# A change to a kernel

A Trainium2 kernel in raw Bass. Each change is traced through the code before it is run; then its result is given, and at the end why.

## The inputs

From the reference program:

~~~python
D_MODEL = 1024
BATCH = 1
SEQ = 256
DEPTH = 1
CHUNK = 64
N_META = 16
Q_BLOCK = 128
EPS = 1e-6
GLA_HEADS = 4
GLA_DK = 64
GLA_DV = 128
GLA_GATE_RANK = 16
GLA_TAU = 16.0
GLA_QK = GLA_HEADS * GLA_DK
GLA_VW = GLA_HEADS * GLA_DV
MLA_HEADS = 4
MLA_Q_RANK = 256
MLA_KV_RANK = 128
MLA_NOPE = 128
MLA_ROPE = 64
MLA_V = 128
MLA_OUT = MLA_HEADS * MLA_V
ROPE_BASE = 10000.0
D_MIX = GLA_VW + MLA_OUT
IN_WIDTHS = (GLA_QK, GLA_QK, GLA_VW, GLA_VW, GLA_GATE_RANK, MLA_Q_RANK, MLA_KV_RANK, MLA_ROPE)
D_IN = sum(IN_WIDTHS)
N_GROUPS = 8
EXPERTS_PER_GROUP = 8
N_EXPERTS = N_GROUPS * EXPERTS_PER_GROUP
TOP_K = 2
D_EXPERT = 512
MOE_BLOCK = 128
DEPTH_2 = 2
N_MEM = 256
N_MIXERS = 2
D_MIX_2 = D_MODEL
XA_HEADS = 4
XA_HEAD_DIM = D_MODEL // 16
D_XA = XA_HEADS * XA_HEAD_DIM
D_TOK = D_MIX_2 - D_XA
CONV_WIDTH = 3
ML_HEADS = 4
ML_HEAD_DIM = D_TOK // ML_HEADS
ML_CHUNK = 64
QK_CONV_WIDTH = 4
D_FF = 256 * int(math.ceil(8 * D_MODEL / 3 / 256))
LN_EPS = 1e-5
def setup_inputs(seed=0):
    out = dict(first_inputs(seed))
    for name, value in second_inputs(seed + 1).items():
        if name != "x":
            out[name + "_2"] = value
    return out
def setup_inputs(seed=0):
    import zlib
    import numpy as np
    out = dict(_drawn_inputs(seed))
    spreads = {}
    factors = {'gla_out_norm': 17.936,
     'mla_q_norm': 5.203,
     'mla_kv_norm': 6.314,
     'router_group_b': 33.719,
     'router_expert_b': 21.985,
     'head_norm_g_2': 29.938,
     'gla_b_a': 3.688,
     'ffn_norm': 7.242}
    for name, (base, spread) in spreads.items():
        noise = np.random.default_rng([zlib.crc32(name.encode()), seed]).standard_normal(out[name].shape)
        drawn = base * np.exp(spread * noise) if base else spread * noise
        out[name] = __import__('jax').numpy.asarray(drawn.astype(out[name].dtype))
    for name, factor in factors.items():
        out[name] = (out[name] * factor).astype(out[name].dtype)
    return out
~~~

## The kernel

This version passes the check below. Parts that the changes do not touch are left out, as marked.

~~~python
import numpy as np
from contextlib import ExitStack
import concourse.bass as bass
from concourse import mybir
F32 = mybir.dt.float32
I32 = mybir.dt.int32
ALU = mybir.AluOpType
ACT = mybir.ActivationFunctionType
AX = mybir.AxisListType
P = 128
D = 1024
KD = D // P
S = 256
TT = S // P
META = 16
L = S + META
# ... lines 17 to 22 left out
RANK, TAU = 16, 16.0
# ... lines 24 to 28 left out
NG, EG, NE, DE = 8, 8, 64, 512
SLOT = 32
FAR = 65536.0
QUAD = P // SLOT
# ... lines 33 to 36 left out
OVER_QUADS = -(-OVER_BLOCKS // QUAD)
OVER_AT = QUADS // 2
SLOTS = 8
XCHUNKS = 3 * NE
XH, XD = 4, 64
NM = 256
# ... lines 43 to 45 left out
FC = 256
NFC = FF // FC
# ... lines 48 to 67 left out
def rep(ap, n):
    return ap.unsqueeze(1).broadcast_to([ap.shape[0], n, ap.shape[1]])
# ... lines 70 to 74 left out
def counts(*names):
    return {name: n + 1 for n, name in enumerate(names)}
SCALE = float(NOPE + ROPE) ** -0.5
N_PARAMS = 22
WARM = 12
# ... lines 80 to 93 stand in the diff
        sem = K.sem
        self.ld = {n: sem("f_ld_" + n) for n in ("x0", "x1", "meta", "small", "params", "a", "lat", "k", "q", "v", "r", "out", "mem", "kv")}
        self.made, self.shown, self.masked = sem("f_made"), sem("f_shown"), sem("f_masked")
        self.turned, self.proj, self.gla, self.mla, self.mem, self.route = (
            sem("f_" + n) for n in ("turned", "proj", "gla", "mla", "mem", "route"))
        self.a_norm, self.a_proj, self.a_gla, self.a_mla, self.a_mem, self.a_route = (
            sem("f_a_" + n) for n in ("norm", "proj", "gla", "mla", "mem", "route"))
        self.v_u, self.v_ut, self.v_gla, self.v_mla, self.v_route = (sem("f_v_" + n) for n in ("u", "ut", "gla", "mla", "route"))
    def sync(self, sp):
        K, M, Y, ld, dram = self.K, self.M, self.Y, self.ld, self.dram
        w_in = dram["w_in"][0].rearrange("(k p) n -> p k n", p=P)
        wqb = dram["mla_w_qb"][0].rearrange("(k p) (h n) -> k p h n", p=P, h=MH)
        def params(dst, src):
            sp.dma_start(dst, src).then_inc(ld["params"], 16)
        for t in range(TT):
            sp.dma_start(K.h[:, t, :], dram["x"][0, t * P:(t + 1) * P, :]).then_inc(ld[f"x{t}"], 16)
        sp.dma_start(M.Wa[:, :, 0:ROPE], w_in[:, :, C_KR:C_KR + ROPE]).then_inc(ld["a"], 16)
        sp.dma_start(M.Wa[:, :, ROPE:ROPE + RANK], w_in[:, :, C_A:C_A + RANK]).then_inc(ld["a"], 16)
        sp.dma_start(M.Wlat[:, :, :], w_in[:, :, C_QL:C_QL + QR + KVR]).then_inc(ld["lat"], 16)
        sp.dma_start(M.Wk[:, :, :], w_in[:, :, C_K:C_K + GH * DK]).then_inc(ld["k"], 16)
        sp.dma_start(M.Wq[:, :, :], w_in[:, :, C_Q:C_Q + GH * DK]).then_inc(ld["q"], 16)
        sp.dma_start(M.Wv[:, :, :], w_in[:, :, C_V:C_V + GH * DV]).then_inc(ld["v"], 16)
# ... lines 116 to 126 left out
        sp.dma_start(M.Wr[:, :, :], w_in[:, :, C_R:C_R + GH * DV]).then_inc(ld["r"], 16)
        params(M.wr[:, :, 0:NG], dram["router_group_w"][0].rearrange("(p k) n -> p k n", k=KD))
        params(M.wr[:, :, NG:NG + NE], dram["router_expert_w"][0].rearrange("(p k) n -> p k n", k=KD))
        params(M.br[:, 0:NG], dram["router_group_b"][0].partition_broadcast(P))
        params(M.br[:, NG:NG + NE], dram["router_expert_b"][0].partition_broadcast(P))
        params(M.fng[:, :], dram["ffn_norm"][0].rearrange("(p k) -> p k", k=KD))
        sp.wait_ge(self.turned, 4)
        sp.dma_start(Y.mem[:, :, :], dram["mem_2"][0].rearrange("(t p) d -> p t d", p=P)).then_inc(ld["mem"], 16)
        sp.dma_start(K.wout[:, :, :], dram["w_out"][0].rearrange("(k p) n -> p k n", p=P)).then_inc(ld["out"], 16)
        sp.wait_ge(self.proj, PROJ["r"])
# ... lines 137 to 143 stand in the diff
                sp.wait_ge(self.mla, MLA["o"])
            if c == 3:
                sp.wait_ge(self.route, ROUTE["h1"])
            if c == 6:
# ... lines 148 to 154 stand in the diff
        uS = M.uT
        us = M.uT[:, :, META:L]
        def group(o, lhs, rhs):
            for k in range(KD):
                i = pe.matmul(o, lhs(k), rhs(k), start=(k == 0), stop=(k == KD - 1))
            return i
# ... lines 161 to 175 left out
        pe.wait_ge(ld["a"], 32)
        pe.wait_ge(self.v_ut, 5)
        group(ps[0:ROPE + RANK, 5, 0:L], lambda k: M.Wa[:, k, :], lambda k: uS[:, k, :]).then_inc(self.proj, 1)
        pe.wait_ge(ld["lat"], 16)
        group(ps[:, 6, 0:L], lambda k: M.Wlat[:, k, QR:QR + KVR], lambda k: uS[:, k, :]).then_inc(self.proj, 1)
# ... lines 181 to 183 left out
        pe.wait_ge(ld["small"], 80)
# ... lines 185 to 188 left out
        pe.wait_ge(ld["k"], 16)
        group(ps[:, 2, 0:L], lambda k: M.Wk[:, k, 0:P], lambda k: uS[:, k, :]).then_inc(self.proj, 1)
        pe.wait_ge(self.made, 2)
        pe.wait_ge(self.a_proj, A_PROJ["sqkv"])
        pe.matmul(ps[:, 4, 0:L], M.inv128[:, :], M.sqkv[:, :], start=True, stop=True).then_inc(self.proj, 1)
# ... lines 194 to 209 left out
        for hh in range(MH):
# ... lines 211 to 224 left out
        for hh in range(MH):
# ... lines 226 to 251 left out
        pe.wait_ge(ld["mem"], 16)
        for t in range(TT):
# ... lines 254 to 256 left out
            i.then_inc(self.mem, 1)
        pe.wait_ge(ld["r"], 16)
# ... lines 259 to 264 left out
        for n, (b, lo) in enumerate(((3, 0), (3, S), (0, 0), (0, S))):
            for hh in range(GH):
                pair, par = divmod(hh, 2)
# ... lines 268 to 285 left out
        pe.wait_ge(self.made, 4)
        scores(0, lambda hh: (6 + hh // 2, (hh % 2) * S), META + P)
        pe.wait_ge(self.a_gla, A_GLA["att"])
# ... lines 289 to 299 stand in the diff
        for t in range(TT):
            for hh in range(GH):
                pair, par = divmod(hh, 2)
# ... lines 303 to 324 left out
        for hh in range(MH):
# ... lines 326 to 331 left out
        pe.wait_ge(ld["out"], 16)
        pe.wait_ge(self.v_gla, V_GLA["y"])
        for t in range(TT):
            for n in range(2):
                for k in range(4):
# ... lines 337 to 359 stand in the diff
        pe.matmul(ps[:, 5, 0:NE], K.earlier[:, :], M.hot[:, 0, :], start=True, stop=True)
        pe.matmul(ps[:, 5, NE:2 * NE], K.earlier[:, :], M.hot[:, 1, :], start=True, stop=False)
        pe.matmul(ps[:, 5, NE:2 * NE], K.ones[:, :], M.hot[:, 0, :], start=False, stop=True)
        pe.matmul(ps[:, 5, 2 * NE:3 * NE], K.ones[:, :], M.hot[:, 0, :], start=True, stop=False)
        pe.matmul(ps[:, 5, 2 * NE:3 * NE], K.ones[:, :], M.hot[:, 1, :], start=False, stop=True).then_inc(self.route, 1)
        values(1)
# ... lines 366 to 375 stand in the diff
                    i = pe.matmul(ps[:, 7, x * 256:(x + 1) * 256], Y.memT[:, k, x * P:(x + 1) * P], Y.wv1[:, k, :],
                                  start=(k == 0), stop=(k == KD - 1))
        i.then_inc(self.mem, 1)
    def blocks(self, pe):
        K, M, ps = self.K, self.M, self.ps
        pe.wait_ge(self.v_route, V_ROUTE["cmp"])
        pe.matmul(ps[0:1, 7, 0:OVER_QUADS * QUAD], K.ones[0:NE, 0:1], M.cmp[:, :], start=True, stop=True).then_inc(self.route, 1)
    def scalar(self, a):
        K, M, Y, ps, ld, dram = self.K, self.M, self.Y, self.ps, self.ld, self.dram
        def copy(dst, src, sem, **kw):
            a.activation(dst, src, ACT.Copy, **kw).then_inc(sem, 1)
        two = lambda b, n: ps[:, b:b + 2, 0:n]
        a.dma_start(M.hM[:, :], dram["meta_tokens"]).then_inc(ld["meta"], 16)
        a.dma_start(M.mixg[:, :], dram["mix_norm"][0].rearrange("(k p) -> p k", p=P), allow_slow_non_contiguous=True).then_inc(ld["meta"], 16)
# ... lines 390 to 393 left out
        for t in range(TT):
            a.wait_ge(ld[f"x{t}"], 16)
            K.ac(a, a.activation(M.junk[:, :], K.h[:, t, :], ACT.Square, scale=D ** -0.5, accum_out=M.ss[:, t:t + 1]))
            root(M.rs[:, t:t + 1], M.ss[:, t:t + 1], P).then_inc(self.a_norm, 1)
        a.wait_ge(ld["meta"], 32)
# ... lines 399 to 404 left out
        for dst, src in small:
            a.dma_start(dst, src, allow_slow_non_contiguous=True).then_inc(ld["small"], 16)
# ... lines 407 to 409 left out
        a.wait_ge(self.proj, PROJ["kv"])
        a.activation(M.sqkv[:, :], ps[:, 6, 0:L], ACT.Square).then_inc(self.a_proj, 1)
        a.wait_ge(self.proj, PROJ["ql"])
        a.activation(M.sqql[:, :, :], ps[:, 7, :].rearrange("p (m t) -> p m t", m=2), ACT.Square).then_inc(self.a_proj, 1)
# ... lines 414 to 454 left out
        for t in range(TT):
            a.wait_ge(self.mem, t + 1)
# ... lines 457 to 462 left out
        for qt in range(TT):
            for hh in range(MH):
# ... lines 465 to 467 left out
                src = ps[:, 6 + hh // 2, (hh % 2) * S:(hh % 2) * S + META + P] if qt == 0 else ps[:, (1, 2, 4, 5)[hh], 0:L]
# ... lines 469 to 484 left out
        for n in range(2):
            a.activation(M.rinv[:, 2 * n:2 * n + 2, :], M.rinv[:, 2 * n:2 * n + 2, :], ACT.Exp, scale=-0.5).then_inc(self.a_gla, 1)
        a.wait_ge(self.mla, MLA["o"])
        copy(M.yT[:, 4:8, :], ps[:, 1:3, :].rearrange("p b (h t) -> p (b h) t", h=2), self.a_mla)
        for t in range(TT):
# ... lines 490 to 510 stand in the diff
    def vector(self, v):
        K, M, ps, ld = self.K, self.M, self.ps, self.ld
# ... lines 513 to 520 left out
        for t in range(TT):
            v.wait_ge(self.a_norm, t + 1)
            c(v.reciprocal(M.rs[:, t:t + 1], M.rs[:, t:t + 1]))
            v.tensor_scalar(K.u[:, t, :], K.h[:, t, :], M.rs[:, t:t + 1], None, ALU.mult).then_inc(self.v_u, 1)
# ... lines 525 to 543 left out
        v.wait_ge(ld["params"], 16 * N_PARAMS)
# ... lines 545 to 570 left out
        for par in range(2):
# ... lines 572 to 581 left out
        for par in range(2):
# ... lines 583 to 587 left out
        for n in range(NCH):
            v.wait_ge(self.gla, GLA["u1"] if n < 2 else GLA["u3"])
# ... lines 590 to 619 left out
        for n in range(2):
            v.wait_ge(self.a_gla, A_GLA["rinv"] + n)
            v.wait_ge(self.v_gla, V_GLA["or0"] + n)
# ... lines 623 to 646 stand in the diff
        def first_hot(out, val, top):
            c(v.tensor_tensor(M.tmp8[:, :, :], val, G8(top, EG), ALU.is_ge))
            c(v.tensor_tensor(M.tmp8[:, :, :], M.tmp8[:, :, :], M.i8[:, :, :], ALU.mult))
            c(v.tensor_reduce(M.t1[:, :], M.tmp8[:, :, :], AX.X, ALU.min))
            c(v.tensor_tensor(out, M.i8[:, :, :], G8(M.t1[:, :], EG), ALU.is_equal))
        first_hot(M.gh[:, :, :], gl, M.t0[:, :])
# ... lines 653 to 658 left out
        c(v.scalar_tensor_tensor(out=M.sel[:, :, :], in0=M.h1[:, :, :], scalar=-BIG, in1=M.sel[:, :, :], op0=ALU.mult, op1=ALU.add))
        c(v.tensor_reduce(M.m2[:, :], M.sel[:, :, :], AX.X, ALU.max))
        v.tensor_tensor(M.ee[:, :], M.m2[:, :], M.m1[:, :], ALU.subtract).then_inc(self.v_route, 1)
        first_hot(M.h2[:, :, :], M.sel[:, :, :], M.m2[:, :])
        for t in range(TT):
            for dst, one in ((M.x1, M.h1), (M.x2, M.h2)):
# ... lines 665 to 671 stand in the diff
        c(v.reciprocal(K.gate[:, 0, :], M.t0[:, :]))
        c(v.tensor_tensor(K.gate[:, 1, :], K.gate[:, 0, :], M.ee[:, :], ALU.mult))
        v.wait_ge(self.route, ROUTE["rank"])
        rank = ps[:, 5, 0:2 * NE].rearrange("p (t e) -> p t e", t=TT)
        v.tensor_tensor(M.pos[:, :, :], rank, rep(M.e32[:, :], TT), ALU.add)
        v.tensor_scalar(M.hot[:, :, :], rank, float(SLOT), FAR, ALU.is_ge, ALU.mult)
# ... lines 678 to 683 left out
        K, M = self.K, self.M
# ... lines 685 to 692 left out
    def bounds(self, v):
        K, M, ps = self.K, self.M, self.ps
# ... lines 695 to 707 left out
        v.tensor_scalar(M.cmp[:, :], K.iota[0:NE, 0:OVER_QUADS * QUAD], M.ecol[:, 0:1], None, ALU.is_ge).then_inc(self.v_route, 1)
    def table(self, v):
        K, M, ps = self.K, self.M, self.ps
# ... lines 711 to 713 left out
        K, M = self.K, self.M
# ... lines 715 to 731 left out
        K.pc(g, g.affine_select(out=K.earlier[:, :], in_=K.ones[:, :], compare_op=ALU.is_gt, fill=0.0, base=0, pattern=[[1, P]],
                                channel_multiplier=-1))
# ... lines 734 to 763 left out
class Experts:
    def __init__(self, K, E, N, X, front):
        sem = K.sem
        self.front = front
        self.K, self.E, self.N, self.X, self.nc, self.ps = K, E, N, X, K.nc, K.ps
# ... lines 769 to 784 left out
    def sync(self, sp):
        K, E = self.K, self.E
        src = [K.dram["expert_w_" + kind][0].rearrange("e (p k) n -> e p (k n)", p=P) for kind in ("gate", "up", "down")]
# ... lines 788 to 810 left out
    def tensor(self, pe):
        K, E, N, ps = self.K, self.E, self.N, self.ps
# ... lines 813 to 849 left out
        def turn_hid():
            for f in range(4):
                i = pe.transpose(ps[:, 0, f * P:(f + 1) * P], E.hid[:, f::4], K.ident[:, :])
            return i
        def combine(x, t):
            for c in range(2):
# ... lines 856 to 861 stand in the diff
            gather().then_inc(self.x_mm, 1)
            if q:
                pe.wait_ge(self.mix_out, q)
# ... lines 865 to 872 left out
        for q in range(QUADS):
            at = 3 * QUAD * q
            if q == 0:
                pe.wait_ge(self.mix_out, 1)
            wait_four(at)
# ... lines 878 to 884 stand in the diff
            if q == 4:
                pe.wait_ge(self.ld_ln, 80)
                pe.wait_ge(self.front.v_route, V_ROUTE["table"])
                pe.transpose(ps[:, 7, 0:104], N.lnr[:, :], K.ident[0:104, 0:104])
                pe.transpose(ps[:, 7, 104:170], N.cqr[:, :], K.ident[0:66, 0:66]).then_inc(self.ln_mm, 1)
# ... lines 890 to 903 left out
                    combine_half(q % 2, m)
                return
            if q == 4:
# ... lines 907 to 913 stand in the diff
                pe.wait_ge(self.x_out, 2 * q + 4)
            combine(q % 2, 1).then_inc(self.c_mm, 1)
# ... lines 916 to 936 left out
    def scalar(self, a):
        K, E, N, ps, dram = self.K, self.E, self.N, self.ps, self.K.dram
# ... lines 939 to 944 left out
        for q in range(QUADS):
            at = 3 * QUAD * q
            a.wait_ge(self.spent, at + QUAD)
# ... lines 948 to 954 stand in the diff
                a.dma_start(N.lnr[8:56, :], dram["ln_g_2"].rearrange("l i (k p) -> (l i k) p", p=P)).then_inc(self.ld_ln, 16)
                a.dma_start(N.lnr[56:104, :], dram["ln_b_2"].rearrange("l i (k p) -> (l i k) p", p=P)).then_inc(self.ld_ln, 16)
# ... lines 957 to 959 left out
            if q == 4:
                a.wait_ge(self.ln_mm, 1)
                a.activation(N.lnT[:, :], ps[:, 7, 0:170], ACT.Copy).then_inc(self.ln_out, 1)
            a.wait_ge(self.h_mm, q + 1)
            a.activation(E.hT[:, :, :], ps[:, 0, :].rearrange("p (f n) -> p f n", f=4), ACT.Copy).then_inc(self.h_out, 1)
# ... lines 965 to 969 left out
            a.activation(E.y[:, :], ps[:, 2:4, :].rearrange("p b n -> p (b n)"), ACT.Copy).then_inc(self.y_out, 1)
            if q == OVER_AT - 1:
                x = q % 2
                used = self.over(a)
                with a.Fori(0, OVER_QUADS) as o:
                    with a.If(used > o * QUAD):
# ... lines 976 to 980 left out
                        a.activation(E.hT[:, :, :], ps[:, 0, :].rearrange("p (f n) -> p f n", f=4), ACT.Copy).then_inc(self.o_h_out, 1)
                        a.wait_ge(self.o_done, o + 1)
                        a.wait_ge(self.o_mix_out, o + 1)
                        a.activation(E.y[:, :], ps[:, 2:4, :].rearrange("p b n -> p (b n)"), ACT.Copy).then_inc(self.o_y, 1)
    def last_tail(self, a):
        K, E, N, ps = self.K, self.E, self.N, self.ps
        for m in range(2):
            cols = slice(m * 512, (m + 1) * 512)
            a.wait_ge(self.spent, XCHUNKS - 2 + 2 * m)
            a.activation(E.y[:, cols], ps[:, 2 + m, :], ACT.Copy).then_inc(self.y_out, 1)
# ... lines 991 to 999 left out
        K, E, N, ps = self.K, self.E, self.N, self.ps
# ... lines 1001 to 1086 left out
AT_FFN = [0, FPOS + 14, 2 * FPOS + 14, 3 * FPOS + 31]
# ... lines 1088 to 1094 left out
DB = {1: 0, 2: 1, 6: 2, 5: 3, 3: 4, 7: 5, 4: 6}
# ... lines 1096 to 1102 left out
def whole(K, M, E, N, X, Y, out):
    nc, ps, sem, dram, h = K.nc, K.ps, K.sem, K.dram, K.h
# ... lines 1105 to 1108 left out
    xs = {n: sem("x_" + n) for n in ("qx", "xs_mm", "xmax", "xp", "xt_mm", "xt_out", "xo_mm", "xo_out", "xy_mm", "xy_out")}
    cs = {n: sem("c_" + n) for n in ("gate", "pad", "b")}
    ls = {n: sem("l_" + n) for n in ("gates", "na", "lf", "em_in", "em", "row", "pad", "conv", "silu", "va", "og", "bc_mm", "col_mm",
                                     "col", "wt", "masked", "sc_mm", "pt", "num_mm", "hv", "hroot", "ogg", "y", "y_mm", "y_out")}
    front = Front(K, M, E, Y)
# ... lines 1114 to 1123 left out
    OUT_K = [3, 0, 1, 2]
    E, QE = CW - 1, QW - 1
    SC = XD ** -0.5
# ... lines 1127 to 1137 left out
    with nc.Block() as block:
# ... lines 1139 to 1176 left out
        def _(pe):
# ... lines 1178 to 1190 left out
            def ffn(n, j):
                at, t0, t1 = AT_FFN[n], slice(0, P), slice(P, S)
                def product(c, p):
                    bank, lo = GU[p]
                    bank += 4 if c % 2 == 0 else 0
                    for which in range(2):
                        i = at + 2 * c + which
                        w, m = w8(i), N.sums[:, sum_slot(n, 2 * c + which), :, :].rearrange("p j (k f) -> p j k f", k=4)
                        for k in range(4):
# ... lines 1200 to 1203 left out
                            mm = pe.matmul(ps[:, bank, lo + which * P:lo + (which + 1) * P], a, b, start=(k == 0), stop=(k == 3))
# ... lines 1205 to 1221 left out
                def down(c, p):
# ... lines 1223 to 1227 left out
                    mm = pe.matmul(ps[:, DB[p], :], a, b, start=(c == 0), stop=(c == NFC - 1))
# ... lines 1229 to 1270 left out
            def group(i, bank):
                wait_chunk(pe, i)
                for f2 in range(2):
                    for k in range(KD):
                        mm = pe.matmul(ps[:, bank, f2 * S:(f2 + 1) * S], w8(i)[:, k, f2 * P:(f2 + 1) * P], N.xT[:, k, :],
                                       start=(k == 0), stop=(k == KD - 1))
                mm.then_inc(s["spent"], 1)
            def tile_group(i, bank, t):
                if t == 0:
                    wait_chunk(pe, i)
                for f2 in range(2):
                    for k in range(KD):
                        mm = pe.matmul(ps[:, bank, f2 * S + t * P:f2 * S + (t + 1) * P], w8(i)[:, k, f2 * P:(f2 + 1) * P],
                                       N.xT[:, k, t * P:(t + 1) * P], start=(k == 0), stop=(k == KD - 1))
                return mm
            def scores(layer):
# ... lines 1287 to 1294 stand in the diff
                for n in range(TT * XH):
                    for m in range(2):
                        i = pe.transpose(ps[:, 4 + n // 2, ((n % 2) * 2 + m) * P:((n % 2) * 2 + m + 1) * P],
                                         X.xp[:, n, m * P:(m + 1) * P], K.ident[:, :])
                i.then_inc(xs["xt_mm"], 1)
            def attend(layer):
                pe.wait_ge(xs["xt_out"], layer + 1)
                for n in range(TT * XH):
                    t, hh = divmod(n, XH)
                    for m in range(2):
                        mm = pe.matmul(ps[:, 4, n * XD:(n + 1) * XD], X.xpT[:, n, m, :], K.memv[:, layer, m, hh * XD:(hh + 1) * XD],
                                       start=(m == 0), stop=(m == 1))
                mm.then_inc(xs["xo_mm"], 1)
            def turn_o(layer):
                pe.wait_ge(xs["xo_out"], layer + 1)
# ... lines 1310 to 1312 left out
                i.then_inc(xs["xy_mm"], 1)
            def out_part(at, n, t, m):
                for k2 in range(2):
                    mm = pe.matmul(yb(t, m), X.mixT[:, 2 * OUT_K[n] + k2, t * P:(t + 1) * P], w2(at + n)[:, k2, m * 512:(m + 1) * 512],
                                   start=(n == 0 and k2 == 0), stop=(n == 3 and k2 == 1))
                if t == 1 and m == 1:
                    mm.then_inc(s["spent"], 1)
                elif n == 3:
                    mm.then_inc(s["bank"], 1)
            def out_memory(at, layer):
                wait_chunk(pe, at)
                pe.wait_ge(xs["xy_out"], layer + 1)
# ... lines 1325 to 1366 left out
            def lstm():
# ... lines 1368 to 1394 left out
                for hh in range(HH):
                    mm = pe.matmul(ps[:, 6 + hh // 2, (hh % 2) * S:(hh % 2 + 1) * S], X.rowsel[:, hh, :], X.Mr[:, :],
# ... lines 1397 to 1403 left out
                def token_group(i, bank):
                    wait_chunk(pe, i)
                    for t in range(TT):
                        for k in range(KD):
                            mm = pe.matmul(ps[:, bank, t * FC:(t + 1) * FC], N.xT[:, k, t * P:(t + 1) * P], w8(i)[:, k, :],
# ... lines 1409 to 1418 left out
                PART = [(0, 1, 0), (2, 1, 64), (3, 4, 0), (5, 4, 64)]
# ... lines 1420 to 1422 left out
                for st in range(TT):
                    for hh in range(HH):
                        o = ps[:, 4 + hh // 2, (hh % 2) * S:(hh % 2 + 1) * S] if st == 0 else ps[:, 6, hh * P:(hh + 1) * P]
                        A, B, lo = PART[hh]
# ... lines 1427 to 1429 left out
                        mm = pe.matmul(o, kb[:, st * P:(st + 1) * P], qb[:, st * P:S], start=False, stop=True)
# ... lines 1431 to 1434 left out
                for t in range(TT):
                    for hh in range(HH):
                        o = ps[:, 4 + 2 * t + hh // 2, (hh % 2) * 256:(hh % 2) * 256 + HD + 1]
                        for st in range(t + 1):
                            mm = pe.matmul(o, X.wt[:, st, hh, t * P:(t + 1) * P], X.va[:, st, hh, :], start=(st == 0), stop=(st == t))
# ... lines 1440 to 1467 left out
        def _(a):
# ... lines 1469 to 1480 left out
            def spread(j, t):
                a.wait_ge(s["turned"], 4 * j + 2 * t + 2)
                for k in range(4):
                    src = ps[:, 2 * t + 1, k * P:(k + 1) * P]
# ... lines 1485 to 1518 left out
            def exps(layer):
                a.wait_ge(xs["xmax"], layer + 1)
                for n in range(TT * XH):
                    a.activation(X.xp[:, n, :], ps[:, 4 + n // 2, (n % 2) * NM:(n % 2 + 1) * NM], ACT.Exp, bias=X.xmx[:, n:n + 1],
                                 scale=SC, accum_out=X.xsum[:, n:n + 1]).then_inc(xs["xp"], 1)
# ... lines 1524 to 1579 left out
        def _(v):
# ... lines 1581 to 1597 left out
            def spread(j, t):
                v.wait_ge(s["turned"], 4 * j + 2 * t + 1)
                for k in range(4):
                    src = ps[:, 2 * t, k * P:(k + 1) * P]
# ... lines 1602 to 1779 left out
                    weight_sums(2, 0)
                    weight_sums(2, 1)
                merged(n, j + 1, 0.5 / ALPHA, at + FPOS)
# ... lines 1783 to 1790 stand in the diff
                v.tensor_scalar(X.xmx[:, :], X.xmx[:, :], -SC, None, ALU.mult).then_inc(xs["xmax"], 1)
            def attended(layer):
                v.wait_ge(xs["xp"], TT * XH * (layer + 1))
                c(v.reciprocal(X.xsum[:, :], X.xsum[:, :]))
                v.wait_ge(xs["xo_mm"], layer + 1)
                v.tensor_tensor(X.xo[:, :, :].rearrange("p t (h e) -> p (t h) e", h=XH),
                                ps[:, 4, :].rearrange("p (n e) -> p n e", e=XD), mid(X.xsum[:, :], XD), ALU.mult).then_inc(xs["xo_out"], 1)
            def turned_out(layer):
                v.wait_ge(xs["xy_mm"], layer + 1)
                v.tensor_copy(X.mixT[:, 6:8, :], ps[:, 5, :].rearrange("p (m t) -> p m t", m=2)).then_inc(xs["xy_out"], 1)
# ... lines 1801 to 1960 left out
def place(nc, into, prefix, at, end, **shapes):
    for name, (shape, dt) in shapes.items():
        into.tiles[name] = nc.alloc_sbuf_tensor_at(prefix + name, list(shape), dt, offset=at)
        at += -(-int(np.prod(shape[1:])) * 4 // 32) * 32
        assert at <= end, (name, at - end)
    return at
def f(*shape):
    return (shape, F32)
def network(nc, dram, out):
    K = Kit()
    K.nc, K.dram = nc, dram
    with ExitStack() as ctx:
        K.sem = lambda name: ctx.enter_context(nc.semaphore(name))
        K.vc, K.ac, K.pc = Chain(K.sem("v_chain")), Chain(K.sem("a_chain")), Chain(K.sem("p_chain"))
        K.ps = ctx.enter_context(nc.psum_tensor("banks", [P, 8, 512], F32))
        base = -(-nc.sbuf_base // 32) * 32
        size = (nc.sbuf_usable_end - base) // 128 * 128
        ctx.enter_context(nc.sbuf_tensor("arena", [P, size // 4], F32))
# ... lines 1979 to 1985 stand in the diff
        at = place(nc, K, "k_", at, end, gate=f(P, 2, TT), slot=f(P, 2, TT), slotq=f(P, QUADS, 2 * TT),
                   table=((1, OVER_QUADS * QUAD + 1), I32))
        work = place(nc, E, "e_", at, end, fng=f(P, KD))
        A = end - SLOTS * 16384
        T = [A + n * 16384 for n in range(SLOTS)]
        place(nc, E, "e_", A, end, W=f(P, SLOTS, 4 * D))
        place(nc, X, "x_", A, T[4], ring=f(P, RING, KD * FC))
        low = place(nc, K, "k_", work, A, u=f(P, TT, D))
        E.arrived = [K.sem(f"e_arrived{n}") for n in range(SLOTS)]
        M.fng = E.fng
        place(nc, M, "p_", T[0], T[1], Wk=f(P, KD, GH * DK), Wq=f(P, KD, GH * DK))
        place(nc, M, "p_", T[1], T[2], Wa=f(P, KD, ROPE + RANK), Wlat=f(P, KD, QR + KVR))
        place(nc, M, "p_", T[2], T[3], Wv=f(P, KD, GH * DV))
        place(nc, M, "p_", T[3], T[4], Wr=f(P, KD, GH * DV))
        place(nc, K, "k_", T[4], T[6], wout=f(P, KD, D))
        place(nc, M, "p_", T[6], end, hM=f(META, D), uM=f(META, D), uT=f(P, KD, L), qT=f(P, 2, S), kT=f(P, 2, L), gx=f(P, 2, L), ge=f(P, 2, L),
              gl=f(P, 2, L), gb=f(P, 2, L), keep=f(P, 2, L))
        place(nc, M, "q_", T[0], T[1], kn=f(P, MH, L), qn=f(P, MH, S), vv=f(P, TT, MH * MV))
# ... lines 2004 to 2027 stand in the diff
        place(nc, M, "q_", k0, w4, junk2=f(P, D))
        place(nc, M, "p_", w5, A, rtq=f(P, 2, S), rtc=f(P, 2, S))
        place(nc, M, "q_", w2, w3, qr=f(ROPE + 1, MH, S))
        n0 = place(nc, E, "e_", low, A, one=f(P, 4, TT, P), pick=f(P, TT, P), mix=f(P, TT, P), mixT=f(P, 2, TT, P))
        n1 = place(nc, E, "e_", n0, A, act=f(P, DE), hid=f(P, DE), xT=f(P, 2, KD, P), hT=f(P, 4, P))
        place(nc, E, "e_", n0, n1, y=f(P, D))
        late = w5 - 12288
# ... lines 2035 to 2048 stand in the diff
        place(nc, X, "x_", n1, A - 4096, act=f(P, 2, 4, P), cb=f(P, 2, 4, 2, P), us=f(P, 3, 2, P), xs=f(P, 4, 4, P), p1=f(P, 2, 2, P))
        place(nc, X, "x_", xe, A - 4096, hs=f(P, 4, 4, P))
        place(nc, X, "x_", n1 + 4096, A - 4096, ud=f(P, 3, 512), pd=f(P, 512))
        place(nc, X, "x_", T[4], end, sums=f(P, SUMS, 4, 512), hT=f(P, NFC, 4, P))
        place(nc, X, "x_", T[4], end, xp=f(P, TT * XH, NM), xpT=f(P, TT * XH, 2, P), pad=f(P, 12, S + QW - 1), cv=f(P, 12, S),
              qkh=f(64, 4, S), rowsel=f(HH, HH, P), wt=f(P, TT, HH, S), va=f(P, TT, HH, HD + 1))
        N.xT, N.b, N.act, N.hT, N.cb, N.us, N.xs, N.ud, N.sums, N.hs, N.p1, N.pd = X.xT, X.b, X.act, X.hT, X.cb, X.us, X.xs, X.ud, X.sums, X.hs, X.p1, X.pd
        X.hh = X.pad[:, :, :].rearrange("p i t -> p (i t)")[:, 0:TT * TOK].rearrange("p (t n) -> p t n", t=TT)
        X.cg = X.wt[:, :, :, :].rearrange("p a b t -> p (a b) t")[:, 0:6, :]
        N.junk = E.one[:, :, :, :].rearrange("p n t k -> p (n t k)")
# ... lines 2059 to 2070 left out
def kernel(**inputs):
# ... lines 2072 to 2076 left out
    dram = {name: nc.dram_tensor("in_" + name, a.shape, mybir.dt.from_np(a.dtype), kind="ExternalInput").ap()
# ... lines 2078 to 2082 left out
~~~

## The check

Each version is built for the chip and then run in the instruction-level simulator with its race detector on. The run must end, and the outputs must be finite and agree with the reference within bounds. A version can fail by a data race, a semaphore race, a deadlock, NaN or inf, wrong values, a read of memory that it has not written, or a refusal by the build. The simulator fills memory that was never written with NaN and refuses most reads of bytes that still belong to an earlier tile.

## Change 1, to the kernel above

~~~diff
--- before.py
+++ after.py
@@ -80,14 +80,14 @@
 PROJ = counts("a", "kv", "ql", "gate", "k0", "okv", "oql", "k1", "q", "v0", "v1", "vm", "r0", "r")
 GLA = counts("ket", "att0", "att", "u0", "u1", "u2", "u3", "o", "on0", "on1")
 MLA = counts("kn0", "kn1", "rope", "qn", "vv", "vvm", "s0", "s1", "s2", "s3", "pt0", "pt1", "o")
-ROUTE = counts("h0", "h1", "t0", "t1", "logits", "rank", "be")
+ROUTE = counts("h0", "t0", "h1", "t1", "logits", "rank", "be")
 A_PROJ = counts("al", "kr", "sqkv", "sqql", "k0", "k1", "q", "v0", "v1", "vm")
 A_GLA = counts("ln", "eb", "enb", "dec", "ket0", "ket1", "kem", "att0", "att", "r0", "r", "sq0", "sq", "rinv", "rinv1")
 A_MLA = counts("rk", "rq", "kn0", "kn1", "qn", "vv", "vvm", "p0", "p1", "p2", "p3", "p4", "p5", "p6", "p7", "pta0", "pt0", "pta1", "ptb",
                "pt", "y")
 V_GLA = counts("x", "na", "b", "ke", "st0", "st1", "st2", "st3", "or0", "or1", "y0", "y")
 V_MLA = counts("ql", "qr", "m0", "m1", "m2", "m3", "p0", "p1")
-V_ROUTE = counts("h0", "h1", "u0", "u1", "ut0", "ut1", "gexp", "dexp", "hot", "cmp", "table")
+V_ROUTE = counts("h0", "h1", "ut0", "ut1", "rs", "gexp", "dexp", "hot", "cmp", "table")
 class Front:
     def __init__(self, K, M, E, Y):
         self.K, self.M, self.E, self.Y, self.nc, self.ps, self.dram = K, M, E, Y, K.nc, K.ps, K.dram
@@ -137,7 +137,8 @@
         sp.wait_ge(self.v_gla, V_GLA["ke"])
         sp.wait_ge(self.a_gla, A_GLA["dec"])
         wkv = [dram["w_kv_mem_2"][l].rearrange("(k p) n -> p k n", p=P) for l in range(2)]
-        sp.dma_start(Y.wkv0[:, :, :], wkv[0]).then_inc(ld["kv"], 16)
+        sp.dma_start(Y.wkv0[:, :, :], wkv[0][:, :, P:512]).then_inc(ld["kv"], 16)
+        sp.dma_start(Y.wk00[:, :, :], wkv[0][:, :, 0:P]).then_inc(ld["kv"], 16)
         sp.dma_start(Y.wk10[:, :, :], wkv[1][:, :, 0:P]).then_inc(ld["kv"], 16)
         for c in (0, 1, 2, 3, 4, 5, 7, 6):
             if c == 0:
@@ -148,7 +149,7 @@
                 sp.wait_ge(self.v_route, V_ROUTE["gexp"])
                 sp.dma_start(Y.wk11[:, :, :], wkv[1][:, :, P:256]).then_inc(ld["kv"], 16)
                 sp.dma_start(Y.wv1[:, :, :], wkv[1][:, :, 256:512]).then_inc(ld["kv"], 16)
-                sp.wait_ge(self.mem, 6)
+                sp.wait_ge(self.mem, 5)
             sp.dma_start(self.E.W[:, c, :], expert_chunk(K, c)).then_inc(self.E.arrived[c], 16)
     def tensor(self, pe):
         K, M, Y, ps, ld = self.K, self.M, self.Y, self.ps, self.ld
@@ -289,11 +290,10 @@
         pe.wait_ge(self.a_gla, A_GLA["r"])
         scores(1, lambda hh: ((1, 2, 4, 5)[hh], 0), L)
         def keys(x):
-            if x == 0:
-                pe.wait_ge(ld["kv"], 32)
-            group(ps[:, 0, x * NM:(x + 1) * NM], lambda k: Y.wkv0[:, k, x * P:(x + 1) * P], lambda k: Y.memT[:, k, :]).then_inc(self.mem, 1)
+            pe.wait_ge(ld["kv"], 48)
+            group(ps[:, 0, x * NM:(x + 1) * NM], lambda k: Y.wkv0[:, k, 0:P], lambda k: Y.memT[:, k, :]).then_inc(self.mem, 1)
         def values(x):
-            group(ps[:, 1, x * 256:(x + 1) * 256], lambda k: Y.memT[:, k, x * P:(x + 1) * P], lambda k: Y.wkv0[:, k, 256:512])\
+            group(ps[:, 1, x * 256:(x + 1) * 256], lambda k: Y.memT[:, k, x * P:(x + 1) * P], lambda k: Y.wkv0[:, k, P:384])\
                 .then_inc(self.mem, 1)
         pe.wait_ge(self.masked, 2)
         pe.wait_ge(self.v_gla, V_GLA["st3"])
@@ -337,23 +337,27 @@
                     pe.matmul(ps[:, 4 + 2 * t + n, :], M.yT[:, k, t * P:(t + 1) * P], K.wout[:, k, n * 512:(n + 1) * 512],
                               start=(k == 0), stop=False)
         pe.wait_ge(self.a_mla, A_MLA["y"])
+        def turn_rows(t):
+            pe.wait_ge(self.v_route, V_ROUTE["h0"] + t)
+            for k in range(KD):
+                i = pe.transpose(ps[:, 4 + 2 * t + k // 4, (k % 4) * P:(k % 4 + 1) * P], K.h[:, t, k::KD], K.ident[:, :])
+            i.then_inc(self.route, 1)
         for t in range(TT):
             for n in range(2):
                 for k in range(4, KD):
                     i = pe.matmul(ps[:, 4 + 2 * t + n, :], M.yT[:, k, t * P:(t + 1) * P], K.wout[:, k, n * 512:(n + 1) * 512],
                                   start=False, stop=(k == KD - 1))
+                if (t, n) == (1, 0):
+                    turn_rows(0)
             i.then_inc(self.route, 1)
-        keys(0)
-        for t in range(TT):
-            pe.wait_ge(self.v_route, V_ROUTE["u0"] + t)
-            for k in range(KD):
-                i = pe.transpose(ps[:, 4 + 2 * t + k // 4, (k % 4) * P:(k % 4 + 1) * P], K.u[:, t, k * P:(k + 1) * P], K.ident[:, :])
-            i.then_inc(self.route, 1)
-        for t in range(TT):
+        def logits(t):
             pe.wait_ge(self.v_route, V_ROUTE["ut0"] + t)
             for k in range(KD):
                 i = pe.matmul(ps[:, 4 + 2 * t, 0:NG + NE], M.rT[:, k, t * P:(t + 1) * P], M.wr[:, k, :], start=(k == 0), stop=(k == KD - 1))
-        i.then_inc(self.route, 1)
+            return i
+        logits(0)
+        turn_rows(1)
+        logits(1).then_inc(self.route, 1)
         keys(1)
         values(0)
         pe.wait_ge(self.v_route, V_ROUTE["hot"])
@@ -366,10 +370,13 @@
     def late_memory(self, pe, q):
         Y, ps = self.Y, self.ps
         if q == 1:
-            pe.wait_ge(self.ld["kv"], 64)
+            pe.wait_ge(self.ld["kv"], 80)
             for x, w in enumerate((Y.wk10, Y.wk11)):
                 for k in range(KD):
                     i = pe.matmul(ps[:, 7, x * NM:(x + 1) * NM], w[:, k, :], Y.memT[:, k, :], start=(k == 0), stop=(k == KD - 1))
+        elif q == 3:
+            for k in range(KD):
+                i = pe.matmul(ps[:, 7, 0:NM], Y.wk00[:, k, :], Y.memT[:, k, :], start=(k == 0), stop=(k == KD - 1))
         else:
             for x in range(2):
                 for k in range(KD):
@@ -490,21 +497,28 @@
             a.wait_ge(self.v_route, V_ROUTE["h0"] + t)
             K.ac(a, a.activation(M.junk2[:, :], K.h[:, t, :], ACT.Square, scale=D ** -0.5, accum_out=M.ss[:, t:t + 1]))
             root(M.rs[:, t:t + 1], M.ss[:, t:t + 1], P).then_inc(self.a_route, 1)
-        a.wait_ge(self.mem, 4)
+        a.wait_ge(self.v_route, V_ROUTE["rs"])
+        for t in range(TT):
+            a.activation(K.u[:, t, :].rearrange("p (k n) -> p k n", k=KD), K.h[:, t, :].rearrange("p (n k) -> p k n", k=KD), ACT.Copy,
+                         scale=M.rs[:, t:t + 1]).then_inc(self.a_route, 1)
+        a.wait_ge(self.mem, 3)
         for par in range(2):
-            a.activation(K.memk[:, 0, par::2, :], ps[64 * par:64 * (par + 1), 0, :].rearrange("p (m t) -> p m t", m=2), ACT.Copy)
+            a.activation(K.memk[0:64, 2 + par, :], ps[64 * par:64 * (par + 1), 0, NM:2 * NM], ACT.Copy)
         a.wait_ge(self.v_route, V_ROUTE["gexp"])
         a.activation(M.ge8[:, :, :], M.ge8[:, :, :], ACT.Exp).then_inc(self.a_route, 1)
         a.wait_ge(self.v_route, V_ROUTE["dexp"])
         a.activation(M.ee[:, :], M.ee[:, :], ACT.Exp).then_inc(self.a_route, 1)
-        a.wait_ge(self.mem, 6)
+        a.wait_ge(self.mem, 5)
         a.activation(K.memv[:, 0, :, :], ps[:, 1, :].rearrange("p (t n) -> p t n", t=TT), ACT.Copy)
     def late_memory_out(self, a, q):
         K, ps = self.K, self.ps
-        a.wait_ge(self.mem, 6 + q)
-        if q == 1:
+        a.wait_ge(self.mem, 5 + q)
+        if q == 3:
             for par in range(2):
-                i = a.activation(K.memk[:, 1, par::2, :], ps[64 * par:64 * (par + 1), 7, :].rearrange("p (m t) -> p m t", m=2), ACT.Copy)
+                i = a.activation(K.memk[0:64, par, :], ps[64 * par:64 * (par + 1), 7, 0:NM], ACT.Copy)
+        elif q == 1:
+            for par in range(2):
+                i = a.activation(K.memk[64:128, par::2, :], ps[64 * par:64 * (par + 1), 7, :].rearrange("p (m t) -> p m t", m=2), ACT.Copy)
         else:
             i = a.activation(K.memv[:, 1, :, :], ps[:, 7, :].rearrange("p (t n) -> p t n", t=TT), ACT.Copy)
         i.then_inc(self.a_mem, 1)
@@ -623,24 +637,25 @@
             v.tensor_tensor(M.yT[:, 2 * n:2 * n + 2, :], M.yT[:, 2 * n:2 * n + 2, :], M.rinv[:, 2 * n:2 * n + 2, :],
                             ALU.mult).then_inc(self.v_gla, 1)
         for t in range(TT):
-            v.wait_ge(self.route, ROUTE["h0"] + t)
+            v.wait_ge(self.route, ROUTE["h0"] + 2 * t)
             v.tensor_tensor(K.h[:, t, :], K.h[:, t, :], ps[:, 4 + 2 * t:6 + 2 * t, :].rearrange("p b n -> p (b n)"),
                             ALU.add).then_inc(self.v_route, 1)
         for t in range(TT):
-            v.wait_ge(self.a_route, t + 1)
-            c(v.reciprocal(M.rs[:, t:t + 1], M.rs[:, t:t + 1]))
-            v.tensor_scalar(K.u[:, t, :].rearrange("p (k n) -> p k n", k=KD), K.h[:, t, :].rearrange("p (n k) -> p k n", k=KD),
-                            M.rs[:, t:t + 1], None, ALU.mult).then_inc(self.v_route, 1)
-        for t in range(TT):
-            v.wait_ge(self.route, ROUTE["t0"] + t)
+            v.wait_ge(self.route, ROUTE["t0"] + 2 * t)
             for b in range(2):
                 i = v.tensor_tensor(M.rT[:, 4 * b:4 * b + 4, t * P:(t + 1) * P],
                                     ps[:, 4 + 2 * t + b, :].rearrange("p (k n) -> p k n", k=4),
                                     mid(M.fng[:, 4 * b:4 * b + 4], P), ALU.mult)
             i.then_inc(self.v_route, 1)
+        v.wait_ge(self.a_route, 2)
+        v.reciprocal(M.rs[:, :], M.rs[:, :]).then_inc(self.v_route, 1)
+        v.wait_ge(self.v_route, V_ROUTE["rs"])
         v.wait_ge(self.masked, 4)
         v.wait_ge(self.route, ROUTE["logits"])
-        c(v.tensor_tensor(M.lg[:, :, :], ps[:, 4:7:2, 0:NG + NE], rep(M.br[:, :], TT), ALU.add))
+        for t in range(TT):
+            i = v.scalar_tensor_tensor(out=M.lg[:, t, :], in0=ps[:, 4 + 2 * t, 0:NG + NE], scalar=M.rs[:, t:t + 1], in1=M.br[:, :],
+                                       op0=ALU.mult, op1=ALU.add)
+        c(i)
         gl = M.lg[:, :, 0:NG]
         c(v.tensor_reduce(M.t0[:, :], gl, AX.X, ALU.max))
         v.tensor_tensor(M.ge8[:, :, :], gl, G8(M.t0[:, :], NG), ALU.subtract).then_inc(self.v_route, 1)
@@ -665,7 +680,7 @@
                 i = v.tensor_tensor(dst[:, t, :].rearrange("p (g e) -> p g e", g=NG), mid(M.gh[:, t, :], EG), rep(one[:, t, :], NG), ALU.mult)
         c(i)
         v.tensor_tensor(M.hot[:, :, :], M.x1[:, :, :], M.x2[:, :, :], ALU.add).then_inc(self.v_route, 1)
-        v.wait_ge(self.a_route, 4)
+        v.wait_ge(self.a_route, 6)
         c(v.tensor_reduce(M.gp[:, :], M.ge8[:, :, :], AX.X, ALU.add))
         c(v.tensor_scalar(M.t0[:, :], M.ee[:, :], 1.0, None, ALU.add))
         c(v.tensor_tensor(M.t0[:, :], M.t0[:, :], M.gp[:, :], ALU.mult))
@@ -856,6 +871,8 @@
                 i = pe.matmul(ps[:, 6 - 2 * t + c, :], E.mixT[:, x, t, :], E.y[:, c * 512:(c + 1) * 512], start=True, stop=True)
             return i
         def pick(q):
+            if q == 0:
+                pe.wait_ge(self.front.a_route, 4)
             pe.wait_ge(self.select, q + 1)
             if q >= 2:
                 pe.wait_ge(self.summed, TT * (q - 1))
@@ -878,7 +895,7 @@
             into(0, at % SLOTS, q % 2, 2 * q + 1).then_inc(self.spent, QUAD)
             if q < QUADS - 1:
                 pick(q + 1)
-            if q in (1, 2):
+            if q in (1, 2, 3):
                 self.front.late_memory(pe, q)
             if q == 0:
                 self.front.blocks(pe)
@@ -907,7 +924,7 @@
                 pe.wait_ge(self.ln_out, 1)
             pe.wait_ge(self.y_out, q + 1)
             pe.wait_ge(self.mix_out, min(q + 2, QUADS))
-            if q in (1, 2):
+            if q in (1, 2, 3):
                 pe.wait_ge(self.front.a_mem, 4 + q)
             combine(q % 2, 0).then_inc(self.c_mm, 1)
             if q < QUADS - 1:
@@ -948,7 +965,7 @@
             a.activation(E.act[:, :], ps[:, 0, :], ACT.Silu).then_inc(self.gate_out, 1)
             if q < QUADS - 1:
                 mix_out(q + 1)
-            if q in (1, 2):
+            if q in (1, 2, 3):
                 self.front.late_memory_out(a, q)
             if q == 3:
                 a.dma_start(N.lnr[0:8, :], dram["final_norm"].rearrange("(k p) -> k p", p=P)).then_inc(self.ld_ln, 16)
@@ -1287,8 +1304,8 @@
                 pe.wait_ge(xs["qx"], 2 * (layer + 1))
                 for n in range(TT * XH):
                     t, hh = divmod(n, XH)
-                    mm = pe.matmul(ps[:, 4 + n // 2, (n % 2) * NM:(n % 2 + 1) * NM], X.qx[:, hh, t * P:(t + 1) * P],
-                                   K.memk[:, layer, hh, :], start=True, stop=True)
+                    mm = pe.matmul(ps[:, 4 + n // 2, (n % 2) * NM:(n % 2 + 1) * NM], X.qx[64 * layer:64 * (layer + 1), hh, t * P:(t + 1) * P],
+                                   K.memk[64 * layer:64 * (layer + 1), hh, :], start=True, stop=True)
                 mm.then_inc(xs["xs_mm"], 1)
             def turn_p(layer):
                 pe.wait_ge(xs["xp"], TT * XH * (layer + 1))
@@ -1783,8 +1800,8 @@
             def queries(layer, bank, at):
                 v.wait_ge(s["spent"], at + 1)
                 src = ps[:, bank, :].rearrange("p (j t) -> p j t", j=2)
-                v.tensor_copy(X.qx[:, 0::2, :], src[0:64, :, :]).then_inc(xs["qx"], 1)
-                v.tensor_copy(X.qx[:, 1::2, :], src[64:128, :, :]).then_inc(xs["qx"], 1)
+                for par in range(2):
+                    v.tensor_copy(X.qx[64 * layer:64 * (layer + 1), par::2, :], src[64 * par:64 * (par + 1), :, :]).then_inc(xs["qx"], 1)
             def highest(layer):
                 v.wait_ge(xs["xs_mm"], layer + 1)
                 c(v.tensor_reduce(X.xmx[:, :], ps[:, 4:8, :].rearrange("p b (n m) -> p (b n) m", n=2), AX.X, ALU.max))
@@ -1979,7 +1996,7 @@
         end = base + size
         c0 = place(nc, K, "c_", base, end, ident=f(P, P), ones=f(P, P), earlier=f(P, P), iota=f(P, P), iota_i=((P, P), I32), eps=f(P, 4),
                    iotaq=f(P, QUADS), h=f(P, TT, D), ones4=f(HH, S))
-        c1 = place(nc, K, "c_", c0, end, memk=f(64, 2, XH, NM))
+        c1 = place(nc, K, "c_", c0, end, memk=f(P, XH, NM))
         at = place(nc, K, "c_", c1, end, memv=f(P, 2, TT, XH * XD))
         N, E, M, X, Y = Kit(), Kit(), Kit(), Kit(), Kit()
         at = place(nc, N, "n_", at, end, lnT=f(P, 170), stats=f(P, TT, 2, 6), mv=f(P, TT, 2), root=f(P, TT), ss=f(P, 2, TT), warm=f(P, 1))
@@ -2004,24 +2021,25 @@
         place(nc, M, "q_", T[1], T[2], sc=f(P, TT * MH, L), ke_t=f(P, TT, 2, S), kem_t=f(P, S), vvM=f(META, MH * MV))
         place(nc, M, "q_", T[2], T[3], pTa=f(P, MH, S), pTb=f(P, MH, P), pTm=f(META, MH, S), att=f(P, TT, GH, P))
         place(nc, M, "q_", T[3], T[4], sq=f(P, GH, S), rinv=f(P, GH, S), yT=f(P, KD, S))
-        place(nc, Y, "y_", T[6], T[7], wkv0=f(P, KD, 512))
+        place(nc, Y, "y_", T[6], T[7], wkv0=f(P, KD, 384))
         place(nc, Y, "y_", work, low, mem=f(P, TT, D))
         place(nc, M, "q_", work, low, st=f(P, NCH, 2, DV))
-        place(nc, M, "p_", c0, c1, junk=f(P, D), sqql=f(P, 2, S), alT=f(RANK, L))
+        place(nc, M, "p_", c0, c1, junk=f(P, D))
         place(nc, M, "p_", c1, c1 + 4096, sqkv=f(P, L), krS=f(ROPE, L), rt=f(ROPE, L))
         w0 = place(nc, M, "w_", low, A, v=f(P, TT, GH * DV), qz=f(P, 2, 2, S))
         w1 = place(nc, M, "w_", w0, A, wqn=f(P, 2, MH, NOPE))
         w2 = place(nc, M, "w_", w1, A, vM=f(P, GH * DV), kem=f(P, 2, 4, 2 * META))
         w3 = place(nc, M, "w_", w2, A, wqr=f(P, 2, MH, ROPE), wqs=f(P, 2, MH, ROPE), wkvb=f(P, 1024), cos=f(P, L), sin=f(P, L), qlT=f(P, 2, S),
                    kvT=f(P, L))
-        w4 = place(nc, M, "w_", w3, A, wr=f(P, KD, NG + NE), br=f(P, NG + NE))
-        k0 = max(w4, low + 31 * 1024 + 512)
+        k0 = low + 35 * 1024 + 512
+        place(nc, M, "w_", k0 - 2624, k0, wr=f(P, KD, NG + NE), br=f(P, NG + NE))
+        place(nc, M, "p_", w3, k0 - 2624, sqql=f(P, 2, S), alT=f(RANK, L))
         w4 = place(nc, M, "w_", k0, A, ke=f(P, 2, L), krz=f(ROPE + 1, 2, L))
         w5 = place(nc, M, "w_", w4, A, wa2=f(RANK, GH * DK), inv128=f(P, P), inv256=f(P, P),
                    mixg=f(P, KD), ba=f(P, 2), gg=f(P, GH), qg=f(P, 2), kvg=f(P, 1), ss=f(P, TT), rs=f(P, TT), ssM=f(META, 1), rsM=f(META, 1),
                    dec=f(P, 2, NCH + 1), mx=f(P, TT * MH), rsum=f(P, TT * MH), warm=f(P, 1))
         place(nc, Y, "y_", w5, A, memT=f(P, KD, NM))
-        place(nc, Y, "y_", w5 - 16384, w5, wk10=f(P, KD, P), wk11=f(P, KD, P), wv1=f(P, KD, 256))
+        place(nc, Y, "y_", w5 - 20480, w5, wk00=f(P, KD, P), wk10=f(P, KD, P), wk11=f(P, KD, P), wv1=f(P, KD, 256))
         place(nc, M, "q_", low, w0, rT=f(P, KD, S))
         place(nc, M, "q_", w0, w1, rg=f(P, GH, S))
         place(nc, M, "p_", k0, w4, rk=f(P, L), rq=f(P, S))
@@ -2035,14 +2053,14 @@
         place(nc, M, "r_", n0, n0 + 2048, lg=f(P, TT, NG + NE), t0=f(P, TT), t1=f(P, TT), ge8=f(P, TT, NG), tmp8=f(P, TT, EG), gh=f(P, TT, NG),
               gp=f(P, TT), sel=f(P, TT, EG), m1=f(P, TT), m2=f(P, TT), h1=f(P, TT, EG), h2=f(P, TT, EG), ee=f(P, TT))
         place(nc, M, "r_", n0 + 2048, n0 + 4096, cnt=f(P, NE), nb=f(P, NE), ends=f(P, NE), first=f(P, 2, TT))
-        place(nc, M, "r_", n0 + 8192, late - 4096, e64=f(P, TT, NE), x1=f(P, TT, NE), x2=f(P, TT, NE), hot=f(P, TT, NE),
+        place(nc, M, "r_", n0 + 8192, late - 8192, e64=f(P, TT, NE), x1=f(P, TT, NE), x2=f(P, TT, NE), hot=f(P, TT, NE),
               gtm=f(P, NE, RANKS - 1), i8=f(P, TT, EG), i8i=((P, TT, EG), I32), i32=f(P, RANKS), i32i=((P, RANKS), I32), e32i=((P, NE), I32),
               ecol=f(NE, 1), cmp=f(NE, OVER_QUADS * QUAD), pos=f(P, TT, NE), e32=f(P, NE), off=f(P, NE))
         place(nc, N, "n_", w5 - 12288, w5, lnr=f(104, P), cqr=f(66, P))
         place(nc, N, "n_", A - 4096, A, g=f(P, D))
         n1 = place(nc, X, "x_", low, A, b=f(P, D))
         place(nc, X, "x_", work, low, xT=f(P, KD, S))
-        xe = place(nc, X, "x_", n1, A - 4096, mixT=f(P, KD, S), qx=f(XD, XH, S), xo=f(P, TT, XH * XD),
+        xe = place(nc, X, "x_", n1, A - 4096, mixT=f(P, KD, S), qx=f(P, XH, S), xo=f(P, TT, XH * XD),
               og=f(P, TT, TOK), room=f(P, 10, P), xmx=f(P, TT * XH), xsum=f(P, TT * XH), wgate=f(P, KD, 2 * HH), bg=f(32 + HH, 1), hg=f(P, TOK))
         place(nc, X, "x_", xe, A - 4096, fx=f(HH, S), fe=f(HH, S),
               ar=f(HH, S), Mr=f(HH, S), em=f(HH, S), col=f(P, 16), den=f(P, TT * HH, 1), hst=f(P, 8, 6), hmv=f(P, 8, 2), hrs=f(P, 8))
~~~

### Trace

1. Diff in order.
 - Counts: ROUTE becomes h0=1, t0=2, h1=3, t1=4, logits=5, rank=6, be=7; V_ROUTE becomes h0=1, h1=2, ut0=3, ut1=4, rs=5, gexp=6.
 - `sync`: `wkv0` narrowed to columns 128:512, a new `wk00`, five `kv` DMAs in all, and `mem` wait 5.
 - `keys`/`values`: wait 48, re-indexed columns; `keys(0)` goes.
 - `turn_rows`, `logits`: transposes of `K.h`, banks 4 to 7.
 - `late_memory`: wait 80, a third part at q=3 in bank 7.
 - Scalar: `K.u` is now made here, scaled by `M.rs`; `memk` is written by partition half.
 - Vector: waits at `+ 2 * t`, `rs` increment, bias with scale in one instruction, `a_route` 6.
 - Experts: `a_route` 4 in `pick(0)`, q=3 added in three places.
 - Second half: `memk`/`qx` by `64 * layer`.
 - Placement: `memk` 4096 bytes, `sqql`/`alT`/`wr`/`br` moved, `k0` moved, `wk00` added, `qx` on 128 partitions.

2. PE route order: t=0 gives `h0`=1. In t=1, n=0 is followed by `turn_rows(0)` (2), and after n=1 comes 3. Then `logits(0)`, `turn_rows(1)` (4), `logits(1)` (5). All match the names. Vector waits 1, 3 for h and 2, 4 for t. `turn_rows(0)` needs `v_route` 1, given after route 1, so there is no cycle. Banks 4 and 5 are overwritten only after the vector add that read them; `turn_rows(1)` needs `v_route` 2, after banks 6 and 7 are read. `logits(t)` needs ut0 or ut1 (3, 4), after bank 4+2t is read.

3. Values: `K.h[:, t, k::KD]` is column n*8+k, the same column that `u[:, t, k*P+n]` holds, without the norm. `scalar=M.rs[:, t:t + 1]` then multiplies the logits before `br` is added. The arithmetic is the same. One operand is in PSUM and one tensor in SBUF, which VectorE allows.

4. Memory keys: `wkv0` columns 0:128 are source columns 128:256, heads 2 and 3, written to `memk[0:64, 2 + par]`. q=3 fills heads 0 and 1 from `wk00`. Layer 1 lies in partitions 64:128, and the score matmul takes both operands from `64 * layer`. `mem` counts: 2 transposes, then 3, 4, 5, then 6, 7, 8; the scalar waits 5+q match.

5. Space: `memk` shrinks from 8192 to 4096 bytes and `k0` goes from low+32256 to low+36352, so the absolute `w5` is unchanged. w3 is low+28864 (4096+4096+4096+2048+1024+13504). `sqql`+`alT` take 3136, ending at low+32000, below k0-2624 = low+33728. `wr`+`br` take 2592 of 2624. `junk` fills its 4096 exactly. w4 = k0+4352 = low+40704; w5 = w4+2496 = low+43200. It fits wherever the old one did.

6. The memory weights: `wk00` low+22720 to 26816, `wk10` to 30912, `wk11` to 35008, `wv1` to 43200. Does `wk10` meet a live `kvT` (27776 to 28864)? The old early DMA, at the same relative place as the new `wk00`, already covered the tail of `wkvb`, which multiplies `kvT`; the deciding matmul lines are left out, but those reads had to be done then too. `sqql` is read for `oql`, before `PROJ["r"]`. `wk00` survives to q=3: the expert tiles end at n1 = low+22528, and the r_ tiles lie below late-8192 = low+22720. This suspicion closes on the printed lines.

7. `wk11` and `wv1` go out at c=6 after `sp.wait_ge(self.v_route, V_ROUTE["gexp"])`, value 6. What in low+30912 to 43200 is still alive then? `wr` was read by logits(1) and `br` by the `lg` instructions, both before gexp. `junk2` (from low+36352) was used by the Squares, before `a_route` 2, which vector waited on. Left are, among others, these small tiles after w4: `wa2` to 41728, `inv128` to 42240, `inv256` to 42752, `mixg` to 42784, `ba` to 42816, `gg` to 42848, `qg` to 42880, `kvg` to 42912, `ss` to 42944, `rs` 42944 to 42976.

8. `rs` therefore lies inside `wv1`, which is contiguous from 35008 to 43200. Who reads `rs` last? Formerly vector, in its `K.u` product, before its own gexp increment. Now scalar: `a.activation(K.u[:, t, :]..., scale=M.rs[:, t:t + 1]).then_inc(self.a_route, 1)`, after `v_route` 5. Vector goes on from 5 through `masked`, route 5, the `lg` instructions, a reduce and the subtract that makes gexp=6. Its next wait on `a_route` is `v.wait_ge(self.a_route, 6)`, after `hot`. So gexp does not imply that scalar's two activations (a_route 3 and 4) have finished.

9. Does another SP wait order them? SP's printed waits before c=6 are ROUTE h1 at c=3 and MLA o earlier; both precede the `K.u` activations. Between `if c == 6:` and the DMA stands only the gexp wait. PE reaches `a_route` 4 only in `pick(0)`, and `mem` 5 is waited on after the two DMAs were issued. Nothing orders scalar's read of `rs` with the DMA's write of the same 32 bytes. The Trainium skill's overview says engines run in parallel and meet only through semaphores. This is an unordered read and write on SBUF.

10. `ld["kv"]`: `keys(1)` waits 48 after `logits(1)`, while SP may issue the fourth and fifth DMAs once gexp is up, which logits(1) itself enables. Before, `keys(0)` waited 32 ahead of the logits, so later increments came after that wait. Now a fourth DMA's increments can help to reach 48 before the first three are whole. The Trainium skill's DMA page says that completion is not FIFO per issuing engine and warns of shared counts. This is a second fault, of the semaphore kind, though on ordinary timing the first three have landed long before.

11. Others: `K.u` written by scalar is covered for the gather by `a_route` 4 in `pick(0)`; vector's 6 counts 2 roots, 2 products, 2 exps. Bank 7 at q=3 is released by `a_mem` 7 before `combine`. Whether `N.g`, at A-4096, is loaded before `memT`'s later last read is not printed.

12. Weighing: the `rs` overwrite by `wv1` is unordered on every schedule, with distinct engines and plain bytes. The `kv` count is the nearest rival, since `wk11` is issued just ahead of `wv1`, but its report depends on how completions of one queue are treated. The forecast is a data race on `M.rs`, with the semaphore fault behind it.

Verdict before the run: it fails with a data race (chance of passing: 7 in 100).

### Result

The version failed with a semaphore race.

~~~text
SemaphoreRace: SP (I-296) increments semaphore 190:f_ld_kv from 48 to 64 and is not ordered after PE (I-1543)'s wait for it >= 48, which can be met by SP (I-283) (incremented it to 16), SP (I-284) (incremented it to 32), SP (I-285) (incremented it to 48) and also by SP (I-284) (incremented it to 32), SP (I-285) (incremented it to 48) and this update: on hardware the wait may pass after either.
~~~

## Trying a fix

Step 10 found this: PE (I-1543) is the wait for 48 in `keys`, SP (I-283) to (I-285) load `wkv0`, `wk00`, `wk10`, and SP (I-296) loads `wk11`. The wait belongs before `logits(0)`. The unordered `M.rs` read of step 8 needs SP to await `a_route` 4.

~~~diff
--- before.py
+++ after.py
@@ -148,4 +148,5 @@
             if c == 6:
                 sp.wait_ge(self.v_route, V_ROUTE["gexp"])
+                sp.wait_ge(self.a_route, 4)
                 sp.dma_start(Y.wk11[:, :, :], wkv[1][:, :, P:256]).then_inc(ld["kv"], 16)
                 sp.dma_start(Y.wv1[:, :, :], wkv[1][:, :, 256:512]).then_inc(ld["kv"], 16)
@@ -291,5 +292,4 @@
         scores(1, lambda hh: ((1, 2, 4, 5)[hh], 0), L)
         def keys(x):
-            pe.wait_ge(ld["kv"], 48)
             group(ps[:, 0, x * NM:(x + 1) * NM], lambda k: Y.wkv0[:, k, 0:P], lambda k: Y.memT[:, k, :]).then_inc(self.mem, 1)
         def values(x):
@@ -356,4 +356,5 @@
                 i = pe.matmul(ps[:, 4 + 2 * t, 0:NG + NE], M.rT[:, k, t * P:(t + 1) * P], M.wr[:, k, :], start=(k == 0), stop=(k == KD - 1))
             return i
+        pe.wait_ge(ld["kv"], 48)
         logits(0)
         turn_rows(1)
~~~

PE now passes 48 before `logits(1)` raises `route` to 5, which precedes `gexp` and the fourth load. `a_route` 4 follows both `K.u` activations, so `wv1` cannot overwrite `rs` early. Neither wait depends on a later SP load, and no count or space total changes. The remaining risk is a fault hidden behind the first, likely at `memT`, now read until q=3, or at unprinted uses of the moved tiles. Chance of passing: 77 in 100.

The patched version passed the check.

The pass confirms that both added orders are enough together; no hunk ran alone, so the `a_route` wait rests on the code, and the patched version was not run on a chip. The patch cures the fault and keeps the change. Part of the price is an extra dependence: the logits of both row tiles now wait for three memory loads. By the code, the `kv` wait could also stand just before `logits(1)`, or stay in `keys` while SP awaits `mem` 3 ahead of `wk11`; neither was run, and both still need the `a_route` wait for `rs`. The forecast's `memT` risk, a guess at left-out lines, did not show.

## Why change 1 failed

The rule comes from the message: an increment that could take the place of one that a wait counts on must be ordered after that wait, or after the counted increments. Before the change, `keys(0)` waited for 32 ahead of the logits, so `gexp`, and with it the third increment, followed that wait.

For `rs` the rule is plainer: a DMA that overwrites a tile must be ordered after every earlier read of it. Vector made the last reads and raised `gexp` itself afterwards; the change made scalar a reader too, and `gexp` does not follow its reads.

A chip can be harmed: the Trainium skill's DMA page says completion is not FIFO per issuing engine and that a shared count can pass early, so `keys(1)` could read an incomplete `wkv0`. That stale read was not run.

The trace in hindsight. Step 10 found the reported fault with the right mechanism; step 12 misranked it. It says "its report depends on how completions of one queue are treated", although step 10 had already cited that completion is not FIFO. It also put the `rs` overwrite first because it was "unordered on every schedule", yet the semaphore pair is just as unordered. Step 12 itself noted that `wk11` is issued "just ahead of `wv1`"; whether that order decided which fault was reported is not shown.

The second fault, steps 7 to 9, stands on the code. The message does not name it and it was not run alone; the patched version does not have it, since `sp.wait_ge(self.a_route, 4)` precedes the DMA. One slip in step 9: `rs=f(P, TT)` holds 8 bytes in a 32-byte slot, so "the same 32 bytes" overstates the overlap. Its list of SP's printed waits is also short: those on `turned`, `PROJ["r"]`, `ke` and `dec` stand there too, but they come earlier and order nothing here. Step 6 says that its suspicion "closes on the printed lines", which is false, since the same step says that the deciding matmul lines are left out.

To carry over. When a change removes or delays the first wait on a semaphore shared by several DMAs, check that each later DMA's issue still depends on that wait having passed, or on all the increments it counts having arrived. A signal that the waiting engine sends before the wait gives neither by itself.
